# A change to a kernel

A Trainium2 kernel in Tile. Each change is traced through the code before it is run; then its result is given, and at the end why.

## The inputs

From the reference program:

~~~python
D_MODEL = 1024
BATCH = 1
SEQ = 256
DEPTH = 1
HEAD_DIM = 64
N_HEADS_A = 8
N_KV_A = 2
GQA_GROUP = N_HEADS_A // N_KV_A
N_HEADS_B = 8
WIDTH_A = N_HEADS_A * HEAD_DIM
WIDTH_B = N_HEADS_B * HEAD_DIM
KV_WIDTH_A = N_KV_A * HEAD_DIM
IN_WIDTH = WIDTH_A + 2 * KV_WIDTH_A + 3 * WIDTH_B
D_FF = 2816
CONV_WIDTH = 3
GRID_W = 64
ROPE_THETA = 10000.0
ROPE_AXIS_DIM = HEAD_DIM // 2
Q_BLOCK = 128
DIL_BLOCK = 64
DILATED_PATTERNS = ((128, 1), (512, 4), (2048, 16))
NORM_EPS = 1e-6
NEG_INF = -1e30
DEPTH_2 = 2
CTX_LEN = 256
ATT_HEADS = 8
ATT_HEAD_DIM = 64
ATT_QK_DIM = ATT_HEADS * 2 * ATT_HEAD_DIM
ATT_V_DIM = ATT_HEADS * 2 * ATT_HEAD_DIM
ROPE_BASE = 10000.0
ROPE_PAIRS = ATT_HEAD_DIM // 4
SSD_D_INNER = 2 * D_MODEL
SSD_HEAD_DIM = 64
SSD_HEADS = SSD_D_INNER // SSD_HEAD_DIM
SSD_GROUPS = 8
SSD_STATE = 128
SSD_CONV = 5
SSD_CHUNK = 128
SSD_CONV_DIM = SSD_D_INNER + 2 * SSD_GROUPS * SSD_STATE
D_FF_2 = 4 * D_MODEL
N_BRANCH = 2
N_MOD = 6
_drawn_inputs = setup_inputs
def setup_inputs(seed=0):
    out = dict(first_inputs(seed))
    for name, value in second_inputs(seed + 1).items():
        if name != "x":
            out[name + "_2"] = value
    return out
def setup_inputs(seed=0):
    import zlib
    import numpy as np
    out = dict(_drawn_inputs(seed))
    spreads = {}
    factors = {'conv_b': 4.52,
     'norm_mix_g_2': 4.553,
     'conv_b_2': 8.0,
     'ssd_d_2': 8.0,
     'ssd_norm_g_2': 7.683,
     'lambda_q1_2': 4.79,
     'lambda_k1_2': 8.0,
     'lambda_q2_2': 8.0,
     'lambda_k2_2': 8.0,
     'attn_subln_g_2': 8.0}
    for name, (base, spread) in spreads.items():
        noise = np.random.default_rng([zlib.crc32(name.encode()), seed]).standard_normal(out[name].shape)
        drawn = base * np.exp(spread * noise) if base else spread * noise
        out[name] = __import__('jax').numpy.asarray(drawn.astype(out[name].dtype))
    for name, factor in factors.items():
        out[name] = (out[name] * factor).astype(out[name].dtype)
    return out
~~~

## The kernel

This version passes the check below. Parts that the changes do not touch are left out, as marked.

~~~python
import math
from contextlib import ExitStack
from itertools import islice
import numpy as np
import concourse.bacc as bacc
import concourse.bass as bass
import concourse.tile as tile
from concourse import mybir
from concourse.bass_utils import run_bass_kernel_spmd
F32 = mybir.dt.float32
F32R = mybir.dt.float32r
I32 = mybir.dt.int32
# ... lines 13 to 18 left out
P = 128
SEGS = (slice(256, 512), slice(0, 256))
EPS = 1e-6
ADD, SUB, MUL, MIN, MAX = ALU.add, ALU.subtract, ALU.mult, ALU.min, ALU.max
# ... lines 23 to 29 left out
for _l in range(2):
    VEC_W.update({
        f"adab{_l}": 48, f"nmix{_l}": 8, f"cw{_l}": 160, f"cb{_l}": 32, f"ssdg{_l}": 16,
# ... lines 33 to 46 left out
    p, w = ap.shape
    return ap.rearrange("p (o w) -> p o w", o=1).broadcast_to([p, n, w])
def blast(ap, n):
    p, w = ap.shape
    return ap.rearrange("p (w o) -> p w o", o=1).broadcast_to([p, w, n])
ROPE1 = np.arange(64).reshape(2, 2, 16).transpose(1, 0, 2).reshape(-1)
CUTS = [slice(a, b) for a, b in ((0, 2), (2, 4), (4, 6), (6, 8))]
B1_STEP = [7] * 12 + [2.8] * 6
FL = (4, 6)
U0, U1 = 6, 4
# ... lines 57 to 62 stand in the diff
    ([("ga", 0), ("ga", 1), ("ga", 2), ("ga", 3), ("gs", 0)],
     [[("ao", 0)], [("ao", 1)], [("ao", 2)], [("ao", 3)], [("gs", 1)], [], [("gs", 2)], [("gs", 3)]]),
)
class Stream:
    def __init__(self, gen, carry=False):
        self.gen, self.credit, self.carry = gen, 0, carry
    def run(self, columns):
        self.credit = columns + (self.credit if self.carry else 0)
        while self.credit > 0:
            n = next(self.gen, None)
# ... lines 73 to 75 left out
class Build:
# ... lines 77 to 79 left out
    def pool(self, name, bufs=1, space=None, reuse=None, side=None):
# ... lines 81 to 86 left out
    def wload(self, src, nk=8, cols=256, after=()):
        nc = self.nc
        raw = self.wraw.tile([P, 8, 256], F32, tag="raw", name="raw")
        nc.sync.dma_start(raw[:, :nk, :cols], src)
        with ExitStack() as es:
            for ins in after:
                es.enter_context(self.tc.issue_after(ins))
            return self.wsplit(raw, nk, cols)
    def wsplit(self, raw, nk, cols):
        nc = self.nc
        w = []
        for c in range(0, cols, 128):
            n = min(128, cols - c)
            hi = self.whl.tile([P, 8, 128], F32R, tag="whi", name="whi")
            lo = self.whl.tile([P, 8, 128], F32R, tag="wlo", name="wlo")
            r = raw[:, :nk, c:c + n]
            h = hi[:, :nk, :n]
            nc.scalar.copy(h, r)
# ... lines 105 to 107 left out
    def wloadB(self, src, pool, bufs):
        nc = self.nc
        raw = self.wraw.tile([P, 8, 256], F32, tag="raw", name="raw")
        nc.sync.dma_start(raw, src)
        hi = pool.tile([P, 8, 256], F32R, tag="whB", name="whB", bufs=bufs)
        lo = pool.tile([P, 8, 256], F32R, tag="wlB", name="wlB", bufs=bufs)
        for ks in (slice(0, 4), slice(4, 8)):
            self.split(hi[:, ks], lo[:, ks], raw[:, ks])
        return hi, lo
    def mmA_g(self, out, w, m, x, tok, nk=8, k0=0, start=True, stop=True):
        whi, wlo = w[m]
        xhi, xlo = x
        for k in range(nk):
            a, b = whi[:, k, :], wlo[:, k, :]
            xh, xl = xhi(k0 + k, tok), xlo(k0 + k, tok)
            self.mmul(out, a, xh, start=start and k == 0, stop=False)
            self.mmul(out, a, xl, start=False, stop=False)
            self.mmul(out, b, xh, start=False, stop=stop and k == nk - 1)
            yield 3 * (tok.stop - tok.start)
    def mm2_g(self, outs, w, x, tok, k0=0, start=True, stop=True):
        kw = dict(skip_group_check=True)
        for k in range(8):
            xh, xl = x[0](k0 + k, tok), x[1](k0 + k, tok)
            for m in range(2):
                whi, wlo = w[m]
                self.mmul(outs[m], whi[:, k, :], xh, stop=False,
                          start=start and k == 0 and (m == 0 or outs[0].tensor is not outs[1].tensor), **kw)
                self.mmul(outs[m], wlo[:, k, :], xh, start=False, stop=False, **kw)
                self.mmul(outs[m], whi[:, k, :], xl, start=False, stop=stop and k == 7, **kw)
            yield 6 * (tok.stop - tok.start)
    def mm2(self, *args, **kw):
        for _ in self.mm2_g(*args, **kw):
            pass
    def mmA(self, *args, **kw):
        for _ in self.mmA_g(*args, **kw):
# ... lines 143 to 146 left out
    def mmH(self, *args, **kw):
        for _ in self.mmH_g(*args, **kw):
            pass
    def mmB_g(self, out, w, x, tok, ks=range(8), start=True):
        whi, wlo = w
        xhi, xlo = x
        kw = dict(skip_group_check=len(ks) < 8)
        for k in ks:
            xh, xl = xhi(k, tok), xlo(k, tok)
            self.mmul(out, xh, whi[:, k, :], start=start and k == 0, stop=False, **kw)
            self.mmul(out, xh, wlo[:, k, :], start=False, stop=False, **kw)
            self.mmul(out, xl, whi[:, k, :], start=False, stop=k == 7, **kw)
            yield 3 * 256
    def mmB(self, *args, **kw):
        for _ in self.mmB_g(*args, **kw):
            pass
    def split(self, hi, lo, src):
        nc = self.nc
        nc.scalar.copy(hi, src)
        return nc.vector.tensor_tensor(out=lo, in0=src, in1=hi.bitcast(F32), op=SUB).ins
    def rsqrt(self, v, pool, n, tag="nw"):
# ... lines 168 to 175 left out
        for _ in range(3):
# ... lines 177 to 180 left out
    def fnorm(self, src, kts, n, dim, pool):
        nc = self.nc
        acc = pool.tile([P, n], F32, tag="sqa", name="sqa")
        for i, k in enumerate(kts):
            if i == 0:
                nc.scalar.activation(out=acc, in_=src(k), func=AF.Square)
            else:
                sq = pool.tile([P, n], F32, tag="sq", name="sq", bufs=2)
                nc.scalar.activation(out=sq, in_=src(k), func=AF.Square)
                nc.vector.tensor_tensor(out=acc, in0=acc, in1=sq, op=ADD)
        return self.rstd([acc], n, dim, pool)
    def rstd(self, accs, n, dim, pool, between=None):
        nc = self.nc
        nt = n // P
        ps = self.psC.tile([P, 512], F32, tag="C", name="psn")
        for t in range(nt):
            for i, acc in enumerate(accs):
                self.mmul(ps[:, t:t + 1], acc[:, t * P:(t + 1) * P], self.one1[:, :1], start=i == 0, stop=i == len(accs) - 1,
                          skip_group_check=True)
# ... lines 200 to 218 left out
        for t in range(nt):
            o = slice(t * P, (t + 1) * P)
            self.last = nc.vector.tensor_scalar(out=dg[:, o], in0=self.con("ident"), scalar1=y[:, t:t + 1], scalar2=-1.0 / 8192,
                                                op0=MUL, op1=MUL).ins
            self.mmul(pr[:, o], self.one1, dg[:, o], start=True, stop=True)
        return pr[:, :n]
    def vec(self, k, i=0, n=None):
        o = VEC_O[k] + i
        return self.vecs[:, o:o + (VEC_W[k] if n is None else n)]
# ... lines 228 to 233 left out
    def setup(self):
# ... lines 235 to 243 left out
        self.psD = es.enter_context(self.pool("psD", 1, space=PSUM))
        self.cons = cp.tile([P, CON_N], F32, name="cons")
        self.vecs = cp.tile([P, VEC_N], F32, name="vecs")
        self.one1 = cp.tile([P, P], F32, name="one1")
        nc.vector.memset(self.one1, 1.0)
    def hview(self, hi, lo):
        return (lambda k, t: hi[:, k, t], lambda k, t: lo[:, k, t])
    def transpose(self, out, in_):
        n = in_.shape[0]
        i = self.nc.tensor.transpose(out, in_, self.con("ident")[:n, :n])
        if self.pin:
            self.tc.keep_in_program_order(i)
    def mmul(self, *args, **kw):
        i = self.nc.tensor.matmul(*args, **kw)
        if self.pin:
            self.tc.keep_in_program_order(i)
    def ada_start(self, wk):
# ... lines 261 to 264 left out
        self.cs = cs = cp.tile([P, 8, 32], F32, name="csil")
        nc.vector.memset(cs, 0.0)
# ... lines 267 to 270 left out
        nc.vector.scalar_tensor_tensor(
            out=cs[:, :, 0:2], in0=th.rearrange("p (k r) -> p k r", r=2), scalar=1.0,
            in1=ch.rearrange("p (k r) -> p k r", r=2), op0=ADD, op1=MUL)
        self.mod = [cp.tile([P, 48, 2], F32, name=f"mod{l}") for l in range(2)]
    def ada(self, l, j, pool):
        for _ in self.ada_g(l, j, pool, (self.psD, "D")):
            pass
    def ada_load(self, l, j, pool, n=2):
        return [self.ada_load1(l, 2 * j + i, pool) for i in range(n)]
    def ada_load1(self, l, i, pool):
        raw = pool.tile([P, 8, 256], F32, tag="araw", name="araw", bufs=2)
        self.nc.sync.dma_start(raw, self.a["ada"][l, i])
        return raw
    def ada_g(self, l, j, pool, psum, pend=None, raws=()):
        nc = self.nc
        raws = list(raws)
        ps = psum[0].tile([P, 512], F32, tag=psum[1], name="psada")
        for i in range(2):
            raw = raws.pop(0) if raws else self.ada_load1(l, 2 * j + i, pool)
            for kk in range(2):
                for q in range(4):
                    self.mmul(ps[32 * q:32 * q + 32, i * 256:(i + 1) * 256], self.cs[:, 2 * q + kk, :],
                                     raw[:, 2 * q + kk, :], start=kk == 0, stop=kk == 1,
                                     skip_group_check=True)
                yield 1024
        sb = pool.tile([P, 512], F32, tag="adasb", name="adasb")
        nc.scalar.copy(sb, ps)
        def later():
            pt = psum[0].tile([P, 512], F32, tag=psum[1], name="psadat")
            for i in range(4):
                self.transpose(pt[:, i * 128:(i + 1) * 128], sb[:, i * 128:(i + 1) * 128])
            m = self.mod[l][:, 4 * j:4 * j + 4, :]
            nc.vector.tensor_reduce(
                out=m, in_=pt.rearrange("p (t q r) -> p t r q", t=4, q=4)[:, :, 0:2, :], axis=AX.X, op=ADD)
            nc.vector.tensor_tensor(out=m, in0=m, in1=blast(self.vec(f"adab{l}", 4 * j, 4), 2), op=ADD)
        if pend is None:
# ... lines 307 to 312 stand in the diff
        nc.vector.scalar_tensor_tensor(out=t, in0=self.mod[l][:, which * 8:which * 8 + 8, col], scalar=1.0,
                                       in1=g, op0=ADD, op1=MUL)
        return t
    def block1(self, xl, xc):
        nc, a = self.nc, self.a
        S = 256
        tk = slice(0, S)
        self.pin = True
        with ExitStack() as es:
            wk = es.enter_context(self.pool("b1", reuse="tile", side="right"))
# ... lines 323 to 328 left out
            raw = self.wraw.tile([P, 8, 256], F32, tag="raw", name="raw")
            wkv = [wf.tile([P, 8, 256], F32R, tag=n, name=n, bufs=2) for n in ("whB", "wlB")]
            for ks in CUTS:
                nc.sync.dma_start(xl[:, ks, :], a["x"][:, ks, :])
                nc.sync.dma_start(raw[:, ks, :], a["w_in"][2, :, ks, :])
            acc = wa.tile([P, S], F32, name="sqa")
            pskv = self.mm.tile([P, 512], F32, tag="mm", name="pskv")
            with self.tc.manual_schedule(engines={ENG.DVE, ENG.Activation}):
                for ks in CUTS:
# ... lines 338 to 342 left out
                    self.split(wkv[0][:, ks, :], wkv[1][:, ks, :], raw[:, ks, :])
                    for t in range(2):
                        for _ in self.mmB_g(pskv[:, t * 256:(t + 1) * 256], wkv, hx, slice(t * 128, (t + 1) * 128),
                                            range(ks.start, ks.stop), t == 0):
                            pass
            for k in range(8):
                if k == 0:
                    nc.scalar.activation(out=acc, in_=xl[:, k, :], func=AF.Square)
                else:
                    sq = wa.tile([P, S], F32, tag="sq", name="sq", bufs=2)
                    nc.scalar.activation(out=sq, in_=xl[:, k, :], func=AF.Square)
                    nc.gpsimd.tensor_tensor(out=acc, in0=acc, in1=sq, op=ADD)
# ... lines 355 to 400 left out
            def products(ci):
                w = self.wloadB(a["w_in"][ci], wf, 2) if ci != 7 else w1
                ps = self.mm.tile([P, 512], F32, tag="mm", name="psqk")
                for t in range(2):
                    for i, n in enumerate(self.mmB_g(ps[:, t * 256:(t + 1) * 256], w, hx, slice(t * 128, (t + 1) * 128))):
# ... lines 406 to 409 left out
            def turn4(y, dst, scale=None):
                pt = self.mm.tile([P, 512], F32, tag="mm", name="ptq")
                for i in range(2):
                    for t in range(2):
                        self.transpose(pt[:, i * 256 + t * 128:i * 256 + t * 128 + 128], y[:, t, i * 128:(i + 1) * 128])
                p3 = pt.rearrange("p (i t) -> p i t", i=2)
                if scale is None:
                    nc.scalar.copy(dst, p3)
# ... lines 418 to 461 left out
            def scores(grp, h):
# ... lines 463 to 466 left out
                for t in range(2):
                    self.mmul(s3[:, t, :], q_[:, t * 128:(t + 1) * 128], k_, start=True, stop=True)
                pr = wa.tile([P, 2, 256], F32, tag="pr", name="pr", bufs=3)
                mx = wa.tile([P, 2], F32, tag="mx", name="mx", bufs=3)
                if grp == "a":
                    nc.vector.tensor_reduce(out=mx, in_=s3, axis=AX.X, op=MAX, negate=True)
                    nc.vector.tensor_tensor(out=mx, in0=mx, in1=sq8[:, :, h], op=MUL)
                    src, sc = s3, [sq8[:, t, h:h + 1] for t in range(2)]
                else:
# ... lines 476 to 479 left out
                    src, sc = pr, [1.0, 1.0]
                for t in range(2):
                    nc.scalar.activation(out=pr[:, t, :], in_=src[:, t, :], func=AF.Exp, scale=sc[t],
                                         bias=mx[:, t:t + 1], accum_out=sm[grp][:, t, h:h + 1])
                return pr
            def turn(pr):
                pt = self.psB.tile([P, 512], F32, tag="B", name="ptp")
                for kt in range(2):
                    for t in range(2):
                        self.transpose(pt[:, kt * 256 + t * 128:kt * 256 + t * 128 + 128], pr[:, t, kt * 128:(kt + 1) * 128])
                pT = wa.tile([P, 2, 256], F32, tag="pT", name="pT", bufs=2)
                nc.scalar.copy(pT, pt.rearrange("p (a b) -> p a b", a=2))
                return pT
            def weigh(grp, h, pT):
                q, hh = h // 4, h % 4
                if hh == 0:
                    po[grp, q] = (self.psC if q == 0 else self.psD).tile([P, 512], F32, tag="CD"[q], name="po")
                ps = po[grp, q]
                for t in range(2):
                    for kt in range(2):
                        v = vA[:, kt, q * 64:(q + 1) * 64] if grp == "a" else vB[:, kt, h * 64:(h + 1) * 64]
                        self.mmul(ps[:, t * 256 + hh * 64:t * 256 + hh * 64 + 64], pT[:, kt, t * 128:(t + 1) * 128], v,
                                  start=kt == 0, stop=kt == 1, skip_group_check=True)
# ... lines 503 to 521 left out
            def mixed(grp):
# ... lines 523 to 525 left out
                for i in range(2):
                    pt = (self.mm if grp == "a" else self.psA).tile([P, 512], F32, tag="mm" if grp == "a" else "A", name="ptm")
                    for m in range(2):
                        for t in range(2):
                            self.transpose(pt[:, m * 256 + t * 128:m * 256 + t * 128 + 128],
                                           o[grp][:, t].rearrange("p h d -> p (h d)")[:, (2 * i + m) * 128:(2 * i + m + 1) * 128])
                    ins = self.split(mhi[:, 2 * i:2 * i + 2], mlo[:, 2 * i:2 * i + 2], pt.rearrange("p (m t) -> p m t", m=2))
                return ins
            wo, pso = {}, {}
            def wout_g(c, half):
# ... lines 536 to 539 left out
                for m in range(2):
                    for k in range(4 * half, 4 * half + 4):
# ... lines 542 to 544 left out
                        self.mmul(out, whi[:, k, :], xh, start=k == 0 and m == 0, stop=False, skip_group_check=True)
                        self.mmul(out, whi[:, k, :], xl_, start=False, stop=False, skip_group_check=True)
                        self.mmul(out, wlo[:, k, :], xh, start=False, stop=k == 7, skip_group_check=True)
# ... lines 548 to 564 left out
            for t in range(2):
                self.mmul(pn[:, t:t + 1], acc[:, t * 128:(t + 1) * 128], self.one1[:, :1], start=True, stop=True,
                          skip_group_check=True)
# ... lines 568 to 606 left out
            for c in range(4):
                if c < 2:
                    for _ in wout_g(c, 1):
# ... lines 610 to 630 left out
                else:
                    acc = sq_[:, 0]
                    nc.vector.tensor_tensor(out=acc, in0=acc, in1=sq_[:, 1], op=ADD)
                    for m, p in enumerate((ps[:, :256], ps1[:, 256:])):
                        nc.vector.tensor_tensor(out=x2[:, m], in0=p, in1=x2[:, m], op=ADD)
                        nc.scalar.activation(out=sq[:, m], in_=x2[:, m], func=AF.Square)
                        nc.vector.tensor_tensor(out=acc, in0=acc, in1=sq[:, m], op=ADD)
# ... lines 638 to 644 left out
            pu = [self.mm.tile([P, 512], F32, tag="mm", name="psu") for _ in range(2)]
            gs = [self.mm2_g([p[:, :256], p[:, 256:]], w, self.hview(*hu), tk) for p, w in zip(pu, ups)]
            self.run_g(gs[0], U0)
            def between():
                self.run_g(gs[0])
                self.run_g(gs[1], U1)
            r = self.rstd([acc], S, 1024, self.cp, between)
            self.run_g(gs[1])
# ... lines 653 to 655 left out
        with ExitStack() as es:
            wk = es.enter_context(self.pool("ffn", reuse="tile"))
            rs = wk.tile([P, S], F32, name="rs")
            nc.scalar.copy(rs, r)
# ... lines 660 to 663 left out
            for k in range(8):
# ... lines 665 to 667 left out
                hi = nc.scalar.copy(hhi[:, k, tk], t)
# ... lines 669 to 674 left out
            for m in range(22):
# ... lines 676 to 690 left out
                for i, u in enumerate(us):
# ... lines 692 to 705 left out
                if m in ADA_UP:
                    for _ in self.ada_g(0, NADA + ADA_UP.index(m), wk, (self.psD, "D"), pend):
# ... lines 708 to 712 left out
            accs, A = [], self.modcoef(0, 1, self.vec("nmix0"), 0)
            xa = wk.tile([P, 8, 256], F32, tag="araw", name="xa", bufs=2)
            for c in range(4):
# ... lines 716 to 722 left out
                self.settle(xl[:, 2 * c:2 * c + 2, :], c, accs, lambda c: wk.tile([P, 512], F32, tag="sq" + "0113"[c], name="sqx"), xa, A)
                while pend:
                    pend.pop()()
                if c < 2:
                    for _ in self.ada_g(0, NADA + 5 + c, wk, (self.psD, "D"), pend):
                        pass
                elif c == 2:
                    wd = self.lead_w(0, wk.tile([P, 8, 128], F32R, name="wdt"))
                    ad = self.ada_g(0, 11, wk, (self.psD, "D"))
                    self.run_g(ad, 2)
            first = self.lead(0, h0, accs, xa, [ad], wd)
        return h0, first
    def modulated(self, wk, x, t0, A, B, hi, lo):
        nc = self.nc
        n = 256
        xa = wk.tile([P, 8, n], F32, tag="araw", name="xa", bufs=2)
# ... lines 739 to 746 left out
    def mix_h(self, l, x, col, wk, h):
        A = self.modcoef(l, 1, self.vec(f"nmix{l}"), col)
        self.modulated(wk, x, 256 * col, A, lambda k: self.mod[l][:, k, col:col + 1], *h)
    def settle(self, x2, c, accs, tile, xa=None, A=None):
# ... lines 751 to 755 left out
        if c == 0:
            accs.append(sq)
        elif c < 3:
            add(accs[0], sq)
        acc = accs[0][:, 0]
        if c == 2:
            add(acc, accs[0][:, 1])
        if c == 3:
            add(acc, sq[:, 0])
            add(acc, sq[:, 1])
# ... lines 766 to 768 left out
    def norm(self, accs, between=None):
        return self.rstd([accs[0][:, 0]], 256, 1024, self.cp, between)
# ... lines 771 to 778 left out
    def mmdt_g(self, out, w, x, t):
        xhi, xlo = x
        for k in range(8):
            self.mmul(out[:, t], w[:, k, :], xhi(k, t), start=k == 0, stop=False, skip_group_check=True)
            self.mmul(out[:64, t], w[:, k, :64], xlo(k, t), start=False, stop=k == 7, skip_group_check=True)
            yield 2 * 256
    def run_g(self, g, n=99):
        for _ in islice(g, n):
            pass
    def lead_w(self, l, w):
        raw = self.wraw.tile([P, 8, 256], F32, tag="raw", name="raw")[:, :, :64]
# ... lines 790 to 821 left out
    def dt_g(self, l, ps, rows, lat_only):
# ... lines 823 to 826 left out
        T = lambda n: self.op.tile([P, 512], F32R, tag="op", name=n).bitcast(F32)
        src = T("dts")
        nc.scalar.copy(src, ps)
        yield
        pt = self.psB.tile([P, 512], F32, tag="B", name="ptdt")
        for c in range(4):
            self.transpose(pt[:, c * 128:(c + 1) * 128], src[:, c * 128:(c + 1) * 128])
        pt = pt.rearrange("p (c j h) -> p c j h", c=4, j=2)
# ... lines 835 to 858 left out
        pc = self.psD.tile([P, 512], F32, tag="D", name="pscs")
# ... lines 860 to 868 left out
        pt = self.psB.tile([P, 512], F32, tag="B", name="ptcs")
# ... lines 870 to 872 left out
        pd = self.psD.tile([P, 512], F32, tag="D", name="psdec")
# ... lines 874 to 882 left out
    def attention(self, l, hx, NQ, psd, psk, psq, wq):
# ... lines 884 to 887 left out
        with ExitStack() as es:
# ... lines 889 to 968 left out
            groups = [[0], [1]] if lat_only else [[0], [1], [2, 3]]
            head = {}
            def scores(h, us):
# ... lines 972 to 979 left out
                for c in range(2):
# ... lines 981 to 983 left out
                    for i, u in enumerate(us):
                        o, qs, kt = ps[:, i * kw:(i + 1) * kw], slice(u * 128, (u + 1) * 128), slice(512 - kw, 512)
                        self.mmul(o, qhl[c][:, qs], khh[c][:, kt], start=True, stop=False)
                        self.mmul(o, qhl[c][half(c), qs], klo[half(c), kt], start=False, stop=True)
                    nc.vector.tensor_reduce(out=mx[:, :n], in_=ps.rearrange("p (a b) -> p a b", a=n), axis=AX.X, op=MAX)
                    nc.vector.tensor_scalar(out=mx[:, :n], in0=mx[:, :n], scalar1=-0.125, scalar2=None, op0=MUL)
                    for i, u in enumerate(us):
# ... lines 991 to 997 left out
                for i, u in enumerate(us):
# ... lines 999 to 1002 left out
            def turn(pr):
# ... lines 1004 to 1007 left out
                nc.scalar.copy(pT, pb.rearrange("p (a b) -> p a b", a=4))
                return pT
            def weigh(h, us, pT):
# ... lines 1011 to 1014 left out
                for i, u in enumerate(us):
                    for kt in range(nk):
                        self.mmul(po[:, u * 128:(u + 1) * 128], pT[:, i * nk + kt, :], V[:, 4 - nk + kt, ve],
# ... lines 1018 to 1033 left out
            def headout(h, o2):
                pb = self.psD.tile([P, 512], F32, tag="D", name="pto2")
# ... lines 1036 to 1048 left out
            for _ in qk_g(0):
                pass
            for _ in v_g(0, (1, 0)):
# ... lines 1052 to 1054 left out
            step = (24 * 512 * 2 + 24 * NQ) / (3 * len(groups))
            units = [(h, us) for h in range(8) for us in groups]
# ... lines 1057 to 1083 left out
    def att_out_g(self, l, hx, att, NQ, c, wk, saved):
# ... lines 1085 to 1088 left out
        if saved:
            for m in range(2 * NQ // 512):
                th = wk.tile([P, 512], F32, tag="th", name="th", bufs=2)
                nc.sync.dma_start(self.cols(th, NQ), self.rows(self.t2d, c, m, NQ))
# ... lines 1093 to 1096 left out
        for m in range(2):
# ... lines 1098 to 1101 left out
            if t.stop == 512:
                th = ths.pop(0)
                nc.vector.scalar_tensor_tensor(out=th, in0=th, scalar=1.0, in1=ps, op0=ADD, op1=MUL)
                nc.sync.dma_start(self.rows(self.t2d, c, m, NQ), self.cols(th, NQ))
    def rows(self, d, c, m, NQ):
        return d[2 * c + m:2 * c + m + 1].rearrange("o p t -> p o t") if NQ == 512 else d[2 * c:2 * c + 2].rearrange("o p t -> p o t")
    def cols(self, t, NQ):
        return t.rearrange("p (o t) -> p o t", t=NQ)
    def gate_g(self, l, g, hx, NQ, c, wk, tags, ths, dst):
# ... lines 1111 to 1113 left out
        for m in range(2):
# ... lines 1115 to 1118 left out
            if t.stop == 512:
# ... lines 1120 to 1122 left out
                if dst is not None:
                    nc.scalar.dma_start(self.rows(dst, c, m, NQ), self.cols(th, NQ))
# ... lines 1125 to 1130 left out
    def ssd(self, l, hx, NQ, att):
# ... lines 1132 to 1137 left out
        with ExitStack() as es:
            wk = es.enter_context(self.pool("ssd", reuse="tile"))
            half = wk.tile([P, 192], F32, name="halfw")
            nc.vector.tensor_scalar(out=half[:, :160], in0=self.vec(f"cw{l}"), scalar1=0.5, scalar2=None, op0=MUL)
            nc.vector.tensor_scalar(out=half[:, 160:], in0=self.vec(f"cb{l}"), scalar1=0.5, scalar2=None, op0=MUL)
# ... lines 1143 to 1189 left out
            for _ in front_g(0):
                pass
            def products(g, us):
# ... lines 1193 to 1196 left out
                if g == 7:
                    self.so = [self.so_g(l, ys, NQ, 0, 0)]
                    for _ in range(6):
# ... lines 1200 to 1202 left out
            for g in range(8):
                us = []
                bg = Stream(products(g, us))
                total = 48 * NQ + (24 * (1536 + NQ) if g < 7 else 0) + 48 * NQ * sum(2 if j == "o" else 1 for j, _ in PLAN[l][1][g])
# ... lines 1207 to 1215 left out
                nc.scalar.copy(Bt, pb.rearrange("p (c n) -> p c n", c=4))
                pcb = self.psC.tile([P, 512], F32, tag="C", name="pscb")
                for c in range(nch):
                    ck = slice(c * 128, (c + 1) * 128)
                    self.mmul(pcb[:, ck], BT[:, ck], CT[:, ck], start=True, stop=True)
# ... lines 1221 to 1227 left out
                for c2 in range(2):
# ... lines 1229 to 1234 left out
                    nc.scalar.copy(t, pb.rearrange("p (i h e) -> p i h e", i=2, h=4))
# ... lines 1236 to 1244 left out
                def state(xw, c, d0, d1, ps=None, stop=True):
                    start = ps is None
                    if start:
                        ps = self.psD.tile([P, 512], F32, tag="D", name="psst")
                    self.mmul(ps[:, d0 * 256:d1 * 256], Bt[:, c, :], xw[:, d0:d1].rearrange("p d h e -> p (d h e)"),
                              start=start, stop=stop)
                    return ps
                def advance(ps, c, d, h):
                    t = wk.tile([P, 4, 64], F32, tag="hst", name="hst", bufs=7)
                    src = ps[:, d * 256:(d + 1) * 256].rearrange("p (h e) -> p h e", h=4)
                    if h is None:
                        nc.scalar.copy(t, src)
                    else:
                        nc.vector.tensor_tensor(out=t, in0=h, in1=blast(hsel(self.dec, c, d, d + 1)[:, 0, :], 64), op=MUL)
                        nc.vector.tensor_tensor(out=t, in0=t, in1=src, op=ADD)
# ... lines 1260 to 1286 left out
                def output(c, E, R):
# ... lines 1288 to 1290 left out
                    for j in range(2):
                        ops = [(xd[c][:, 0], E[:, 1])] + [(hin[d, c], R[:, d]) for d in range(2) if hin[d, c] is not None]
                        for i, (lt, rt) in enumerate(ops):
                            for b in range(2):
                                h = 2 * j + b
                                self.mmul(py[64 * b:64 * b + 64, j, (c % 2) * 128:(c % 2) * 128 + 128], lt[:, h, :], rt[:, h, :],
                                          start=i == 0, stop=i == len(ops) - 1, skip_group_check=True)
                    t = slice(0, 256) if lat_only else slice((c % 2) * 128, (c % 2) * 128 + 128)
                    if c % 2 or not lat_only:
                        ck = slice(c * 128 + 128 - (t.stop - t.start), c * 128 + 128)
                        for j in range(2):
                            nc.vector.scalar_tensor_tensor(out=yy[j][:, ck], in0=xT[j][:, ck], scalar=self.vec(f"d{l}", 2 * g + j, 1),
# ... lines 1303 to 1308 left out
                if not lat_only:
                    hin[0, 3] = advance(p2, 2, 0, None)
                    hb_st2 = wk.tile([P, 4, 64], F32, tag="hst", name="hst2", bufs=7)
                    nc.scalar.copy(hb_st2, p2[:, 256:].rearrange("p (h e) -> p h e", h=4))
# ... lines 1313 to 1315 left out
                if lat_only:
                    p3 = state(xw, 3, 0, 2, p2)
                    t = wk.tile([P, 2, 4, 64], F32, tag="hs2", name="hs2", bufs=2)
                    nc.scalar.copy(t, p3.rearrange("p (d h e) -> p d h e", d=2, h=4))
# ... lines 1320 to 1340 left out
                for i, c in enumerate(order):
# ... lines 1342 to 1347 left out
                if g == 7:
                    self.so.append(self.so_g(l, ys, NQ, 1, 0))
                    self.run_g(self.so[1][1], 6)
# ... lines 1351 to 1371 left out
    def so_g(self, l, ys, NQ, c, i, ps=None):
        kh = 1 - i
        w = self.wload(self.a["w_so"][l, c, kh])
# ... lines 1375 to 1379 left out
        return ps, self.mm2_g(outs, w, yx, slice(0, NQ), k0=8 * kh, start=i == 0, stop=i == 1)
    def ysplit(self, l, kt, hi, lo, y):
        nc = self.nc
        gv = self.vec(f"ssdg{l}", kt, 1)
        nc.scalar.activation(out=hi, in_=y, func=AF.Identity, scale=gv)
        nc.vector.scalar_tensor_tensor(out=lo, in0=y, scalar=gv, in1=hi.bitcast(F32), op0=MUL, op1=SUB)
    def merge_mlp(self, l, hx, ys, NQ, xsrc, es_x, es_op):
        nc, a = self.nc, self.a
        last = l == 1
        tq = slice(0, NQ)
        cols = range(NQ // 256)
# ... lines 1391 to 1393 left out
        ar = ea.enter_context(self.pool("ar", reuse="tile", side="right"))
        with ExitStack() as es:
            wk = es.enter_context(self.pool("mg", reuse="tile"))
            thg = wk.tile([P, 8, NQ], F32, name="thg")
            run = self.run_g
# ... lines 1399 to 1407 left out
            for _, g in self.so:
                run(g)
            xs = []
            for c in range(4):
                th = thg[:, 2 * c:2 * c + 2, :]
                t2 = [wk.tile([P, 512], F32, tag="t2", name="t2", bufs=3) for _ in range(NQ // 256)]
                outs = self.so[c][0] if c < 2 else None
                for i in range(2):
                    if i == 1 or c > 1:
                        outs, g = (so0 if c == 0 else self.so_g(l, ys, NQ, c, i, outs))
                    if c == 0 and i == 1:
                        if last:
# ... lines 1420 to 1423 left out
                    if i == 0:
                        nc.sync.dma_start(th, self.gsd[2 * c:2 * c + 2].rearrange("o p t -> p o t"))
                        for m, t in enumerate(t2):
                            nc.sync.dma_start(self.cols(t, NQ), self.rows(self.t2d, c, m, NQ))
                if last:
# ... lines 1429 to 1434 left out
                    nc.vector.tensor_tensor(out=tt, in0=tt, in1=u, op=ADD)
                if c == 1:
                    for col in cols:
                        t = xp.tile([P, 8, 256], F32, name=f"x{l}{col}")
                        nc.sync.dma_start(t, xsrc[col])
                        xs.append(t)
            ms = []
            for k in range(8):
                mh = self.op.tile([P, 512], F32R, tag="op", name="mh")
                ml = self.op.tile([P, 512], F32R, tag="op", name="ml")
                self.split(mh[:, tq], ml[:, tq], thg[:, k, :])
                ms.append((mh, ml))
            mx = (lambda k, t: ms[k][0][:, t], lambda k, t: ms[k][1][:, t])
            m2 = self.cp.tile([P, 8, 2], F32, tag="m2", name="m2")
            nc.vector.tensor_scalar(out=m2, in0=self.mod[l][:, 16:24, :], scalar1=0.5, scalar2=None, op0=MUL)
            h = self.new_h()
            A = [self.modcoef(l, 4, self.vec(f"nmlp{l}"), col) for col in cols]
            B = lambda col, k, n=1: self.mod[l][:, 24 + k:24 + k + n, col]
            w2 = {}
            accs = {col: [] for col in cols}
            xa = [None if last else ar.tile([P, 8, 256], F32, tag="araw", name="xa", bufs=2) for _ in cols]
            def sqt(c, col):
                if c == 0:
                    return (wk if col else ar).tile([P, 512], F32, tag="yr" if col else "sqf", name="sqf", bufs=3 if col else 1)
                if c < 3 or col:
                    return wk.tile([P, 512], F32, tag="t2", name="sqt", bufs=3)
                return ar.tile([P, 512], F32, tag="sql", name="sql")
            def o2_g(c, col):
                if c not in w2:
                    w2[c] = self.wload(a["w_o2"][l, c])
                t = slice(256 * col, 256 * col + 256)
                ps = self.mm.tile([P, 512], F32, tag="mm", name="pso")
                yield from self.mm2_g([ps[:, :256], ps[:, 256:]], w2[c], mx, t)
                x2 = xs[col][:, 2 * c:2 * c + 2, :]
                for m in range(2):
                    k = 2 * c + m
                    nc.vector.scalar_tensor_tensor(out=x2[:, m], in0=ps[:, m * 256:m * 256 + 256], scalar=m2[:, k, col:col + 1],
                                                   in1=x2[:, m], op0=MUL, op1=ADD)
                self.settle(x2, c, accs[col], lambda c: sqt(c, col), xa[col], A[col])
                for m in range(2 if last else 0):
# ... lines 1475 to 1480 left out
            if last:
# ... lines 1482 to 1485 left out
            else:
# ... lines 1487 to 1490 left out
                r = self.norm(accs[1], lambda: run(g))
# ... lines 1492 to 1495 left out
        with ExitStack() as es:
# ... lines 1497 to 1520 left out
            def up(cs):
                for c in cs:
                    w = self.wload(a["w_m1"][l, c])
                    for m in range(2):
                        ps = self.mm.tile([P, 512], F32, tag="mm", name="psm1")
                        if last:
                            self.mmA(ps[:, :258], w, m, hx, slice(0, 258))
                            lift(c, m, ps)
                        else:
                            self.mmA(ps, w, m, hx, tq)
                            u = wk.tile([P, NQ], F32, tag="rl", name="rl", bufs=2)
                            nc.scalar.activation(out=u, in_=ps, func=AF.Relu)
# ... lines 1533 to 1539 stand in the diff
                    w = self.wload(a["w_m2"][l, c, q])
                    for m in range(2):
                        k = 2 * c + m
                        ps = self.mm.tile([P, 512], F32, tag="mm", name="psm2")
                        self.mmA(ps[:, toks], w, m, dx, toks, k0=8 * q)
                        for col in cols:
                            t = slice(col * 256, (col + 1) * 256)
                            if t.start >= toks.start and t.stop <= toks.stop:
                                nc.vector.scalar_tensor_tensor(
                                    out=xs[col][:, k, :], in0=ps[:, t], scalar=self.mod[l][:, 40 + k, col:col + 1],
                                    in1=xs[col][:, k, :], op0=MUL, op1=ADD)
                    if q == 3 and toks.start == 0:
                        self.settle(xs[0][:, 2 * c:2 * c + 2, :], c, sums, sq3, xo, Ao)
            def sq3(c):
                if c in (0, 3):
                    return ar.tile([P, 512], F32, tag="sqf" if c == 0 else "sql", name="sq3")
# ... lines 1556 to 1558 left out
            if last:
# ... lines 1560 to 1563 left out
                r = self.norm(accs[0], lambda: run(gs[1]))
                rs = wk.tile([P, 256], F32, name="rs")
                nc.scalar.copy(rs, r)
                for c in range(2):
                    for m in range(2):
                        lift(c, m, pss[c][m])
            else:
                up1(0, ctx, w1[0])
                ad = self.ada_g(1, 0, ar, (self.psD, "D"), raws=[self.ada_load1(1, 0, ar)])
                r = self.norm(accs[0], lambda: up1(1, ctx, w1[1]))
                self.apply(xa[0], r, lambda k: B(0, k), h, 0)
                run(ad, 2)
                up1(0, lat, w1[0])
# ... lines 1577 to 1582 stand in the diff
                down(q - 1, tq)
            if not last:
                down(3, ctx)
                h = self.new_h()
                self.mix_h(1, xs[1], 1, ar, h)
                wd = self.lead_w(1, wk.tile([P, 8, 128], F32R, name="wdt"))
                ad = self.ada_g(1, 11, ar, (self.psD, "D"))
                self.run_g(ad, 2)
            Ao = self.vec("fin") if last else self.modcoef(1, 1, self.vec("nmix1"), 0)
            xo = ar.tile([P, 8, 256], F32, tag="araw", name="xo", bufs=1 if last else 2)
            down(3, lat)
            if last:
# ... lines 1595 to 1604 left out
    def layer(self, l, xs, h, first, es_x, es_new):
        nc = self.nc
        NQ = 512 if l == 0 else 256
        hx = self.hview(*h)
        xsrc = []
        for col in range(NQ // 256):
            d = self.dr.tile([P, 8, 256], F32, tag=f"xd{l}{col}", name=f"xd{l}{col}")
            nc.sync.dma_start(d, xs[col])
# ... lines 1613 to 1641 left out
def pack_vecs(i):
    t = lambda v: np.asarray(v, np.float32).reshape(-1, P).T
    row = lambda v: np.broadcast_to(np.asarray(v, np.float32).reshape(1, -1), (P, np.asarray(v).size))
# ... lines 1645 to 1653 left out
    inter = lambda v: np.stack([t(v[:2816]), t(v[2816:])], 2).reshape(P, 44)
# ... lines 1655 to 1661 left out
    for l in range(2):
        put(f"adab{l}", t(i["ada_b_2"][l]))
# ... lines 1664 to 1673 left out
def constants():
# ... lines 1675 to 1683 left out
    ar = (tok // 64).astype(np.float32)[:, None] * inv
    ac = (tok % 64).astype(np.float32)[:, None] * inv
    c = np.concatenate([np.cos(ar), np.cos(ar), np.cos(ac), np.cos(ac)], 1)
    s_ = np.concatenate([-np.sin(ar), np.sin(ar), -np.sin(ac), np.sin(ac)], 1)
    rope1 = np.concatenate([v[:, ROPE1].reshape(2, P, 64).transpose(1, 0, 2).reshape(P, 128) for v in (c, s_)], 1).astype(np.float32)
    ang = np.concatenate([ar, ac], 1)
# ... lines 1690 to 1694 left out
def alibi():
# ... lines 1696 to 1700 left out
    with np.errstate(divide="ignore"):
# ... lines 1702 to 1704 left out
    return b.reshape(8, 2, P, 256).transpose(0, 2, 1, 3)
def tileT(x):
    x = np.asarray(x, np.float32)
    return np.ascontiguousarray(x.T.reshape(-1, P, x.shape[0]).transpose(1, 0, 2))
def wtile(w, cols=256):
    w = np.asarray(w)
    k, m = w.shape
    return np.ascontiguousarray(w.reshape(k // P, P, m // cols, cols).transpose(2, 1, 0, 3))
def prepare(i):
    i = {k: np.asarray(v) for k, v in i.items()}
    d = {"x": tileT(i["x"][0]), "ctx": tileT(i["ctx_2"][0]), "cons": constants()[0], "rope1": constants()[1], "alibi": alibi()}
    d["vecs"], d["vb1"], d["lam"] = pack_vecs(i)
    d["cc"] = np.ascontiguousarray(
        np.stack([i["c_2"][0].reshape(8, P), i["c_ctx_2"].reshape(8, P)], 2).transpose(1, 0, 2).reshape(P, 16))
    cols = np.concatenate([64 * np.arange(10)[:, None] + ROPE1, np.arange(640, 2304).reshape(-1, 64)])
    d["w_in"] = wtile(i["w_in"][:, cols.reshape(-1)])
    d["oab"] = np.stack([np.broadcast_to(i[n][None], (P, 512)) for n in ("outa_norm_g", "outb_norm_g")])
    d["w_out"] = wtile(i["w_out"])
    wu = i["w_up"].reshape(1024, 2, 22, 128).transpose(0, 2, 1, 3).reshape(1024, 5632)
# ... lines 1724 to 1729 stand in the diff
        (0, 1024), (1024, 2048), (2048, 3072), (3072, 5120), (5120, 7168), (7168, 8192), (8192, 9216),
        (9216, 9280), (9280, 10304), (10304, 11328)))
    pair = lambda x, y: np.stack([x.reshape(1024, 8, 128), y.reshape(1024, 8, 128)], 2).reshape(1024, 2048)
    d["w_qk"] = L(lambda l: wtile(pair(q[l], k[l])))
    d["w_v"] = L(lambda l: wtile(v[l]))
    d["w_z"] = L(lambda l: wtile(z[l]))
    d["w_xs"] = L(lambda l: wtile(xs[l]))
    d["w_bc"] = L(lambda l: wtile(pair(B[l], C[l])))
    d["w_dt"] = L(lambda l: wtile(dt[l], 64)[0])
    d["w_ga"] = L(lambda l: wtile(ga[l]))
    d["w_gs"] = L(lambda l: wtile(gs[l]))
    ks = lambda m: (lambda t: t.reshape(t.shape[0], P, -1, 8, 256).transpose(0, 2, 1, 3, 4))(wtile(m))
    d["w_ao"] = L(lambda l: wtile(i["w_attn_o_2"][l]))
    d["w_so"] = L(lambda l: ks(i["w_ssd_o_2"][l]))
    d["w_o2"] = L(lambda l: wtile(i["w_out_2"][l]))
    d["w_m1"] = L(lambda l: wtile(i["w_mlp1_2"][l]))
    d["w_m2"] = L(lambda l: ks(i["w_mlp2_2"][l]))
    return {k: np.ascontiguousarray(v) for k, v in d.items()}
def kernel(**inputs):
# ... lines 1749 to 1757 left out
    return np.ascontiguousarray(o.transpose(2, 1, 0).reshape(1, 256, 1024))
~~~

## The check

Each version is built for the chip and then run in the instruction-level simulator with its race detector on. The run must end, and the outputs must be finite and agree with the reference within bounds. A version can fail by a data race, a semaphore race, a deadlock, NaN or inf, wrong values, a read of memory that it has not written, or a refusal by the build. The simulator fills memory that was never written with NaN and refuses most reads of bytes that still belong to an earlier tile. Tile gives a tile its slot at its first write; tiles of one tag take their slots in the order in which the code first writes them, while other ready work may be reordered; a deadlock over slots is found when the kernel is built. The race detector takes semaphore waits and drains, with what follows from them, as order. Queue order serves between TensorE's matmuls and transposes, except in the row-tile case below; on another engine it does not order a compute instruction's write after an earlier compute instruction's read, whatever the distance. It also counts as data races, when nothing orders them, two engines on one PSUM bank and 32-partition quadrant, reads included; two matmuls from different row tiles of one tiling mode into one bank and quadrant; and two Pool instructions in which different Q7 cores both read or both write the same 16 partitions, the cores being counted from each operand's start partition. A wait on an engine's compute instruction covers its earlier compute instructions. Most reads of SBUF or PSUM bytes last written under another tensor's name are refused, padding included.

## Change 1, to the kernel above

~~~diff
--- before.py
+++ after.py
@@ -57,6 +57,8 @@
 AF_K = 5
 NADA = 4
 ADA_UP = (8, 10, 12, 15, 18)
+ADA1 = (((1, 2, 3), 1), ((1, 2, 3, 4), 0), ((5, 6, 7, 8), 0), ((9, 10), 0))
+ADA1_2 = (5, 8, 11)
 DT_STEP = (1, 3, 4, 5, 6, 7, 8)
 PLAN = (
     ([("gs", 0), ("gs", 1), ("gs", 2)], [[("o", 0)], [("o", 1)], [("o", 2)], [("o", 3)], [], [], [], [("gs", 3)]]),
@@ -307,6 +309,39 @@
             later()
         else:
             pend.append(later)
+    def ada_sum_g(self, l, groups, pool):
+        nc = self.nc
+        accs = pool.tile([P, 4, 512], F32, tag="araw", name="aacc", bufs=2)
+        raw = pool.tile([P, 4, 512], F32, tag="araw", name="araw", bufs=2)
+        for ps, col in groups:
+            for q, p in enumerate(ps):
+                t = accs[:, q, :]
+                for kh in range(2):
+                    nc.sync.dma_start(raw, self.a["ada1"][p, kh])
+                    for k in range(4):
+                        s = self.cs[:, 4 * kh + k, col:col + 1]
+                        if kh == 0 and k == 0:
+                            nc.vector.tensor_scalar(out=t, in0=raw[:, k, :], scalar1=s, scalar2=None, op0=MUL)
+                        else:
+                            nc.vector.scalar_tensor_tensor(out=t, in0=raw[:, k, :], scalar=s, in1=t, op0=MUL, op1=ADD)
+                if q == len(ps) - 1:
+                    self.ada_close(l, col, [(p, accs[:, q, :]) for q, p in enumerate(ps)], pool)
+                yield 0
+    def ada_close(self, l, col, v, pool):
+        nc = self.nc
+        n, p0 = len(v), v[0][0]
+        ps = self.psD.tile([P, 512], F32, tag="D", name="psada")
+        for q, (_, acc) in enumerate(v):
+            self.mmul(ps[32 * q:32 * q + 32, :], self.one1[:, :32], acc, start=True, stop=True, skip_group_check=True)
+        sb = pool.tile([P, 512], F32, tag="adasb", name="adasb")
+        nc.scalar.copy(sb[:32 * n], ps[:32 * n])
+        pt = self.psD.tile([P, 512], F32, tag="D", name="psadat")
+        for i in range(4):
+            self.transpose(pt[:, i * 128:i * 128 + 32 * n], sb[:32 * n, i * 128:(i + 1) * 128])
+        o = 4 * p0
+        src = pt.rearrange("p (i q r) -> p q i r", i=4, q=4)[:, :n, :, 0]
+        nc.vector.tensor_tensor(out=self.mod[l][:, o:o + 4 * n, col].rearrange("p (q i) -> p q i", i=4), in0=src,
+                                in1=self.vec(f"adab{l}", o, 4 * n).rearrange("p (q i) -> p q i", i=4), op=ADD)
     def modcoef(self, l, which, g, col):
         nc = self.nc
         t = self.cp.tile([P, 8], F32, tag=f"A{which}{col}", name="Acoef")
@@ -1533,7 +1568,7 @@
                             nc.vector.tensor_tensor(out=u, in0=u, in1=u, op=MUL)
                             hidden(2 * c + m, tq, u)
                     if 4 < c < 15 and not last:
-                        self.ada(1, c - 4, ar)
+                        self.run_g(adas, 2 if c in ADA1_2 else 1)
             dx = (lambda k, t: hid[k][0][:, t], lambda k, t: hid[k][1][:, t])
             def down(q, toks):
                 for c in range(4):
@@ -1577,6 +1612,7 @@
                 up1(1, lat, w1[1])
                 run(ad)
             self.pin = False
+            adas = None if last else self.ada_sum_g(1, ADA1, ar)
             up(range(2, 4))
             for q in range(1, 4):
                 up(range(4 * q, 4 * q + 4))
@@ -1724,6 +1760,7 @@
     d["w_up"] = wtile(wu)
     d["w_down"] = wtile(i["w_down"])
     d["ada"] = np.stack([wtile(i["ada_w_2"][l]) for l in range(2)])
+    d["ada1"] = np.ascontiguousarray(wtile(i["ada_w_2"][1], 512).reshape(12, P, 2, 4, 512).transpose(0, 2, 1, 3, 4))
     w = i["w_in_2"]
     L = lambda f: np.stack([f(l) for l in range(2)])
     q, k, v, z, xs, B, C, dt, ga, gs = (w[:, :, a:b] for a, b in (
~~~

### Trace

1. The diff, hunk by hunk.
   - Constants: `ADA1` holds four groups `(pieces, col)`, and `ADA1_2 = (5, 8, 11)`.
   - `ada_sum_g`: two [P,4,512] tiles of tag `araw` (bufs=2), DMAs from `ada1`, DVE multiply-adds into `accs`.
   - `ada_close`: two psD "D" tiles, `adasb`, and a write of one column of `mod[l]`.
   - `up`: `self.ada(1, c - 4, ar)` becomes `run_g(adas, 2 or 1)`.
   - `merge_mlp`: `adas` is created before `up(range(2, 4))`.
   - `prepare`: the new array `ada1`.

2. Does the generator finish? It yields once per piece: 3+4+4+2 = 13. The calls come at c = 5..14, which is ten, plus one extra at 5, 8 and 11, so 13. The close stands before its `yield 0`, so the last group closes at c=14. First trips: c=5 takes pieces 1 and 2 of column 1, and c=6 takes piece 3 and closes. Middle: c=7 takes piece 1 of column 0, c=8 pieces 2 and 3, c=9 piece 4 and closes. Then c=10 takes 5, c=11 takes 6 and 7, c=12 takes 8 and closes, c=13 takes 9, c=14 takes 10 and closes.

3. Host layout. `wtile(..., 512)` of a 1024×6144 matrix gives (12, 128, 8, 512). The reshape to (12,P,2,4,512) and the transpose give [p, kh, P, 4, 512]. `ada1[p, kh]` is [P,4,512] and fits `raw`. Its k is `4*kh + k`, the index used in `self.cs[:, 4 * kh + k, col:col + 1]`. The old path pairs `cs[:, 2*q+kk]` with `raw[:, 2*q+kk]`, the same k order. The declaration of the DRAM inputs lies in left-out lines.

4. Slots. A [P,4,512] tile has 2048 floats, as does [P,8,256], so the tag does not grow. Do `accs` and `raw` starve anybody? `xa[0]` is last used at `self.apply(xa[0], ...)`, and the raws of `ada_g(1, 0, ...)` are consumed by `run(ad)`, both in code before `up(range(2, 4))`. The later `xa` of `mix_h` and `xo` are first written after c=14, when both new tiles have had their last use. `raw` is one tile rewritten by each DMA. Tile places a wait between the DVE reads and the next DMA write, so it is slow but ordered. No slot cycle appears.

5. DVE operands. `tensor_scalar` takes `cs[...]`, a [P,1] fp32 scalar in SBUF, and `scalar_tensor_tensor` reads `raw` and `t`, both in SBUF from partition 0, in place on `t` at identical addresses. The start quadrants are equal, so the cross-quadrant hang described in the Trainium skill, "VectorE: DVE Perf Modes", does not arise. The first write of each `t` is the k=0, kh=0 one, so nothing stale is summed.

6. Matmuls. `ps[32*q:32*q+32, :]` is 32 partitions × 512 fp32, one full bank. The stationary operand is `one1[:, :32]`, K=128. Each q has its own quadrant and a single start/stop matmul, so no `has_written` bits are shared. The result is the sum over partitions of acc, the required dot product, repeated over 32 rows. For n=3, rows 0..95 are written and `nc.scalar.copy(sb[:32 * n], ps[:32 * n])` reads exactly those. For n=2 it is rows 0..63.

7. Transposes. `sb[:96, 128 columns]` goes to `pt[:, i*128 : i*128+96]`, with identity [:96,:96]. The reader `[:, :n, :, 0]` takes offsets i*128 + 32*q for q < n, all written. The destination index 4*(p0+q)+i matches piece p0+q, block i. The bias view has the same order. The final DVE add has one PSUM input. psD has one slot; `pt` waits for the copy out of `ps`, and the next group's `ps` waits for the add. Every row tile starts at partition 0, so two row tiles do not meet in a bank.

8. Coverage of `mod[1]`. The old calls j = 1..10 each wrote `self.mod[l][:, 4 * j:4 * j + 4, :]`, both columns. Now column 0 gets pieces 1..10, entries 4..43. Column 1 gets pieces 1..3 only, entries 4..15. `ada_g(1, 0, ...)` and `ada_g(1, 11, ...)` still write both columns of 0..3 and 44..47. So `mod[1][:, 16:44, 1]` now has no printed writer.

9. Who reads column 1 of layer 1?
   - `mix_h(1, xs[1], 1, ...)` uses `modcoef(1, 1, ..., 1)`, entries 8..15, and B entries 0..7. All are written.
   - In `merge_mlp` with l=1, `cols = range(1)`, so `modcoef(l, 4, ...)` and B use column 0 only. The down scalar with `40 + k, col` also uses column 0.
   - `nc.vector.tensor_scalar(out=m2, in0=self.mod[l][:, 16:24, :], scalar1=0.5, ...)` stands outside any `if last` and reads both columns. With l=1 it reads entries 16..23 of column 1, which were pieces 4 and 5.

10. Could those bytes have been set otherwise? `self.mod = [cp.tile([P, 48, 2], ...)]` is the last line of `ada_start`, followed directly by `def ada`, so no memset follows there. `nc.vector.memset(cs, 0.0)` fills `cs` only. The tile is persistent in `cp` and its name has one owner. Left-out lines might hold another write, but the old code had no need of one, since every entry was computed. The use of `m2` is `m2[:, k, col:col + 1]` with col 0, so the bad column never reaches the output. The read itself is still made, on every schedule.

11. Weighing. The new sums, shapes, slots and PSUM work close. What remains is one certain read in layer 1's merge: eight elements per partition of `mod[1]`, column 1, never written, which the check refuses. Since the memory is filled with NaN, the same event could be named as NaN in `m2`, but the cause is the unwritten read, and the outputs would otherwise be right. The forecast is a refusal of that read.

Verdict before the run: it reads memory that it has not written, or goes out of bounds (chance of passing: 7 in 100).

### Result

The version read memory that it had not written, or went out of bounds.

~~~text
RuntimeError: Attempt to read data for sbuf tensor mod1_316 (id: 64) accessed memory that's partially uninitialized
~~~

## Trying a fix

Step 9 found it: `mod1_316` (id 64) is `self.mod[1]`, and "partially uninitialized" fits entries 16..23, whose column 1 the `m2` line reads although `ADA1` stops that column at piece 3. The repair tried is to limit this read to the columns in `cols`.

~~~diff
--- before.py
+++ after.py
@@ -1482,5 +1482,5 @@
             mx = (lambda k, t: ms[k][0][:, t], lambda k, t: ms[k][1][:, t])
             m2 = self.cp.tile([P, 8, 2], F32, tag="m2", name="m2")
-            nc.vector.tensor_scalar(out=m2, in0=self.mod[l][:, 16:24, :], scalar1=0.5, scalar2=None, op0=MUL)
+            nc.vector.tensor_scalar(out=m2[:, :, :len(cols)], in0=self.mod[l][:, 16:24, :len(cols)], scalar1=0.5, scalar2=None, op0=MUL)
             h = self.new_h()
             A = [self.modcoef(l, 4, self.vec(f"nmlp{l}"), col) for col in cols]
~~~

With l=1, `len(cols)` is 1, so only column 0 of entries 16..23 is read, and pieces 4 and 5 of the second group write it. With l=0 it is 2 and nothing changes. The printed reader of `m2` takes `col` from `cols`, so the unwritten half of the tile stays unread. No space, tile or semaphore pattern is added. The remaining risk is a reader of column 1 in left-out lines, or a value fault that the refusal hid. Chance of passing: 88 in 100.

The patched version passed the check.

The patched version passed in the simulator; it was not run on a chip. The text before the run put pieces 4 and 5 both in the second group of `ADA1`; piece 4 is in the second group and piece 5 in the third, and both are of column 0, so entries 16..23 of that column are written all the same. The pass confirms that the `m2` read was the refused one and that no later read or value fault stood behind it. The patch cures the fault: layer 1 no longer reads column 1 of entries 16..23, layer 0 keeps both columns, and nothing of the change is given up. Column 1 of 16..43 stays unwritten, and no printed line reads it.

## Why change 1 failed

The deciding rule comes from the check: memory that was not written may as a rule not be read by a VectorE instruction such as the `m2` line, whether or not the result is used. Before the change, `self.ada(1, c - 4, ar)` wrote both columns for pieces 1 to 10, and that protected the full-width read.

By the printed code a chip would not be harmed: the multiply is elementwise, and layer 1 uses `m2[:, k, col:col + 1]` with `col` 0 only, so the stale column reaches no output.

The trace in hindsight. The forecast was right. Step 8 decided it by counting which entries of column 1 keep a writer, and step 9 found the one printed reader that takes both columns of the gap. Both hold. Step 4 rested partly on left-out lines: it places the last use of `xa[0]` but not of `xa[1]`, which holds the other `araw` slot. Step 10 allowed for a write in left-out lines; the message, with the repair, shows that no such write covers all of the entries that `m2` reads. The patched version keeps the new sums, transposes and `araw` tiles unchanged, so the doubts closed in steps 4 to 7 hold in the simulator. The trace named no second fault, and the run showed none.

To carry over. When a change computes only the columns of a persistent tile that are needed, list every read of that tile and compare its slice with the new writes, including whole-width reads whose extra results nobody uses.
